# A change to a kernel

A Trainium2 kernel in Tile. Each change is traced through the code before it is run; then its result is given, and at the end why.

## The inputs

From the reference program:

~~~python
D_MODEL = 1024
BATCH = 1
SEQ = 512
DEPTH = 1
MIX_WIDTH = D_MODEL
RET_HEADS = 4
RET_DK = MIX_WIDTH // (2 * RET_HEADS)
RET_DV = MIX_WIDTH // (2 * RET_HEADS)
RET_WIDTH = RET_HEADS * RET_DV
RET_CHUNK = 128
DIFF_HEADS = 4
DIFF_DQK = MIX_WIDTH // (4 * DIFF_HEADS)
DIFF_DV = 2 * DIFF_DQK
DIFF_WIDTH = DIFF_HEADS * DIFF_DV
Q_BLOCK = 128
IN_SPLITS = [RET_HEADS * RET_DK, RET_HEADS * RET_DK, RET_WIDTH, RET_WIDTH,
             DIFF_HEADS * 2 * DIFF_DQK, DIFF_HEADS * 2 * DIFF_DQK, DIFF_WIDTH]
IN_COLS = sum(IN_SPLITS)
IN_OFFSETS = [int(o) for o in np.cumsum(IN_SPLITS)[:-1]]
PEER_HEADS = 8
PEER_TOPK = 16
N_KEYS = 128
N_EXPERTS = N_KEYS * N_KEYS
PEER_DQ = 256
PEER_TOKEN_BLOCK = 128
RMS_EPS = 1e-6
NEG_INF = -1e30
CHUNK = 64
EPS = 1e-6
N_HEADS_A = 8
N_KV_A = 2
HEAD_DIM = 64
ROT_DIM = HEAD_DIM // 4
ROPE_THETA = 500000.0
N_IDX_HEADS = 8
IDX_DIM = 32
IDX_ROT_DIM = IDX_DIM // 4
TOPK_MAX = 256
WIDTH_A = N_HEADS_A * HEAD_DIM
N_POOL_GROUPS = 4
def setup_inputs(seed=0):
    out = dict(first_inputs(seed))
    for name, value in second_inputs(seed + 1).items():
        if name != "x":
            out[name + "_2"] = value
    return out
def setup_inputs(seed=0):
    import zlib
    import numpy as np
    out = dict(_drawn_inputs(seed))
    spreads = {}
    factors = {'diff_lambda': 6.481,
     'diff_subln_g': 3.642,
     'norm_ffn_g': 3.312,
     'norm_g_2': 5.734,
     'merge_bias_2': 8.0,
     'q_norm_g_2': 8.0,
     'k_norm_g_2': 8.0}
    for name, (base, spread) in spreads.items():
        noise = np.random.default_rng([zlib.crc32(name.encode()), seed]).standard_normal(out[name].shape)
        drawn = base * np.exp(spread * noise) if base else spread * noise
        out[name] = __import__('jax').numpy.asarray(drawn.astype(out[name].dtype))
    for name, factor in factors.items():
        out[name] = (out[name] * factor).astype(out[name].dtype)
    return out
~~~

## The kernel

This version passes the check below. Parts that the changes do not touch are left out, as marked.

~~~python
from contextlib import ExitStack
import numpy as np
import concourse.bass as bass
import concourse.tile as tile
from concourse import mybir
F32 = mybir.dt.float32
F32R = mybir.dt.float32r
BF16 = mybir.dt.bfloat16
F16 = mybir.dt.float16
I32 = mybir.dt.int32
U32 = mybir.dt.uint32
AF = mybir.ActivationFunctionType
OP = mybir.AluOpType
AX = mybir.AxisListType
P = 128
D = 1024
T = 512
NT = T // P
EPS = 1e-6
NEG = -1e30
GONE = -3e38
TWO_PI = 2.0 * np.pi
LI = 0.8 - 0.6 * float(np.exp(-0.0))
def shape_constants():
    r = np.arange(P, dtype=np.float64)
    d = np.arange(T, dtype=np.float64)
    parts = {"ident": np.eye(P)}
# ... lines 28 to 34 left out
    dist = r[:, None] - (d[None, :] - (T - P))
    parts["ali"] = np.where(dist >= 0, -dist, NEG)
    parts["row"] = np.tile(np.arange(float(P)), (P, 1))
    half = r // 64
    parts["blk"] = np.where(half[None, :] <= half[:, None], 0.0, NEG)
    parts["iota"] = np.tile(np.arange(16.0), (P, 1))
    fa = np.float32(500000.0) ** (-np.arange(8, dtype=np.float32) / np.float32(8))
    fi = np.float32(500000.0) ** (-np.arange(4, dtype=np.float32) / np.float32(4))
    parts["freq"] = np.tile(np.concatenate([fa, fi]).astype(np.float32), (P, 1))
    cnt = np.stack([1.0 / np.minimum(np.arange(16) + 1, w) for w in (2, 4, 8, 16)])
    parts["icnt"] = np.tile(cnt.reshape(1, -1), (P, 1))
    at, out = {}, []
    n = 0
    for k, v in parts.items():
        v = np.asarray(v, np.float32)
        at[k] = (n, v.shape[1])
        n += v.shape[1]
        out.append(v)
    return np.ascontiguousarray(np.concatenate(out, axis=1)), at
def bcast_rows(ap, n):
    return bass.AP(tensor=ap.tensor, offset=ap.offset, ap=[[0, P], [1, n]])
class Net:
    def __init__(self, tc, ctx, a, const_at, dbg=None):
        self.tc, self.nc, self.ctx, self.a = tc, tc.nc, ctx, a
        self.dbg = dbg or {}
        self.const_at = const_at
        nc = self.nc
        pool = lambda name, bufs=1, **k: ctx.enter_context(tc.tile_pool(name=name, bufs=bufs, **k))
# ... lines 63 to 66 left out
        self.ident = self.const(self.keep, "ident")
        self.xs, self.ei, self.gw, self.s = {}, {}, {}, {}
        self.xd = [self.dram.tile([P, D], F32, name=f"xd{t}") for t in range(NT)]
        self.xnd = {t: self.dram.tile([P, D], F32, name=f"xnd{t}") for t in GATHER}
        self.half = self.keep.tile([P, 16], F32, name="half")
        nc.gpsimd.memset(self.half, -0.5)
        self.turn = 0
        self.whole = True
    def load(self, pool, ts, src):
        for t in ts:
            xt = pool.tile([P, D], F32, name=f"x{t % 3}")
            self.nc.sync.dma_start(xt, src(t))
            self.xs[t] = xt
    def const(self, pool, name):
        o, n = self.const_at[name]
        t = pool.tile([P, n], F32, name="c_" + name)
        self.nc.sync.dma_start(t, self.a["consts"][:, o:o + n])
        return t
    def row(self, pool, ap, n, name, **k):
        t = pool.tile([P, n], F32, name=name, **k)
        self.nc.sync.dma_start(t, bcast_rows(ap, n))
        return t
    def show(self, name, ap, idx=None):
        if name in self.dbg:
            o = self.a["dbg_" + name]
            self.nc.sync.dma_start(o if idx is None else o[idx], ap)
    def acc(self):
        return self.ps.tile([P, 512], F32, name="acc", bufs=4)
    def sc(self):
        return self.ps.tile([P, 512], F32, name="sc", bufs=2)
    def sa(self, i):
        return self.acc() if i % 2 else self.sc()
    def tr(self):
        return self.ps.tile([P, 4, P], F32, name="tr", bufs=2)
    def split(self, hi, lo, src, eng=None):
        self.nc.scalar.activation(hi, src, AF.Copy)
        (eng or self.nc.vector).tensor_tensor(lo, src, hi.bitcast(F32), OP.subtract)
    def rstd(self, ss, n, width):
        nc = self.nc
        ms = self.wk.tile([P, 16], F32, name="ms", bufs=3)
        nc.vector.tensor_scalar(ms[:, :n], ss, 1.0 / width, EPS, op0=OP.mult, op1=OP.add)
        r = self.wk.tile([P, 16], F32, name="rstd", bufs=3)
        nc.gpsimd.tensor_tensor(r[:, :n], ms[:, :n], self.half[:, :n], OP.pow)
        return r
    def norm(self, out, x, g, scratch=None):
        nc = self.nc
        ss = self.wk.tile([P, 1], F32, name="ss", bufs=3)
        nc.scalar.activation(out if scratch is None else scratch, x, AF.Square, accum_out=ss)
        r = self.rstd(ss, 1, D)
        nc.vector.scalar_tensor_tensor(out, x, r[:, :1], g, op0=OP.mult, op1=OP.mult)
    def tsplit(self, hl, src, k0, i, bank=None):
        nc = self.nc
        for j in range(0, src.shape[1] // P, 4):
            p = (bank or self.tr)()
            for c in range(4):
                nc.tensor.transpose(p[:, c, :], src[:, (j + c) * P:(j + c + 1) * P], self.ident)
            at = (slice(None), slice(k0 + j, k0 + j + 4), slice(i * P, (i + 1) * P))
            if len(hl) == 1:
                nc.scalar.activation(hl[0][at], p, AF.Copy)
            else:
                self.split(hl[0][at], hl[1][at], p)
    def pair(self, n):
        if n == 1 and self.whole:
            return self.tp.tile([P, 8, P], F32, name="Tall"),
        hi = self.tp.tile([P, 8, n * P], F32R, name="Thi", padded_shape=[P, 8, self.tpn * P])
        lo = self.tp.tile([P, 8, n * P], F32R, name="Tlo", padded_shape=[P, 8, self.tpn * P])
        return hi, lo
    def weights(self, w, c0, n, nk, whole=False):
        nc = self.nc
        v = lambda b: b[:, :2 * n].rearrange("p (a n) -> p a n", a=2)
        for kk in range(0, nk, 2):
            raw = v(self.ws.tile([P, D], F32, name="raw", bufs=self.nraw))
            nc.sync.dma_start(raw, w[kk * P:(kk + 2) * P, c0:c0 + n].rearrange("(a p) n -> p a n", p=P))
            parts = [raw]
            if not whole:
                parts = [v(self.ws.tile([P, D], F32R, name=x, bufs=3)) for x in ("whi", "wlo")]
                self.turn += 1
                self.split(*parts, raw, nc.gpsimd if self.turn % self.lo_of[1] < self.lo_of[0] else None)
            for i in range(2):
                yield kk + i, [x[:, i, :] for x in parts]
    @staticmethod
    def passes(x, w):
        if len(x) == 1:
            return [(x[0], w[0])]
        return [(x[0], w[0]), (x[0], w[1]), (x[1], w[0])]
    def proj(self, hl, w, c0, n, nk, ntile, evac, k0=0):
        ps = [self.acc() for _ in range(ntile)]
        for k, parts in self.weights(w, c0, n, nk, len(hl) == 1):
            for i in range(ntile):
                ws = self.passes([x[:, k0 + k, i * P:(i + 1) * P] for x in hl], parts)
                for q, (x, y) in enumerate(ws):
                    self.nc.tensor.matmul(ps[i][:, :n], x, y, start=k == 0 and q == 0,
                                          stop=k == nk - 1 and q == len(ws) - 1)
        for i in range(ntile):
            evac(i, ps[i][:, :n])
    def projT(self, hl, w, c0, ntile, dst, scales, pool):
        nc = self.nc
        ncol = ntile * P
        if ntile == 1 and len(hl) == 2:
            def evac(i, p):
                t = pool.tile([P, 512], F32, name="pjt")
                nc.scalar.activation(t, p, AF.Copy)
                q = self.tr()
                for c in range(4):
                    nc.tensor.transpose(q[:, c, :], t[:, c * P:(c + 1) * P], self.ident)
                if len(set(scales)) == 1:
                    nc.scalar.activation(dst, q, AF.Copy, scale=scales[0])
                else:
                    for c in range(4):
                        nc.scalar.activation(dst[:, c, :], q[:, c, :], AF.Copy, scale=scales[c])
            self.proj(hl, w, c0, 512, 8, 1, evac)
            return
        ps = [self.acc() for _ in range(4)]
        for k, parts in self.weights(w, c0, 512, 8, len(hl) == 1):
            for c in range(4):
                ws = self.passes([x[:, c * P:(c + 1) * P] for x in parts], [x[:, k, :] for x in hl])
                for q, (x, y) in enumerate(ws):
                    nc.tensor.matmul(ps[c][:, :ncol], x, y, start=k == 0 and q == 0, stop=k == 7 and q == len(ws) - 1)
        for c in range(4):
            nc.scalar.activation(dst[:, c, :], ps[c][:, :ncol], AF.Copy, scale=scales[c])
    def mixer_setup(self, pool):
# ... lines 188 to 190 left out
        self.rkT = pool.tile([P, 4, T], F32, name="rkT")
        self.dkT = pool.tile([P, 4, T], F32, name="dkT")
        self.rv = pool.tile([P, NT, 512], F32, name="rv")
        self.dv = pool.tile([P, NT, 512], F32, name="dv")
        gs = self.row(pool, a["diff_subln_g"], P, "g_sub")
        nc.vector.tensor_scalar(gs, gs, 1.0 - LI, None, op0=OP.mult)
        self.gs = gs
        lam = pool.tile([P, 4], F32, name="lam")
        with self.tc.tile_pool(name="lp", bufs=1) as lpp:
            lp = self.row(lpp, a["diff_lambda"], 256, "lp")
            scr = lpp.tile([P, 64], F32, name="scr")
            for i in range(2):
# ... lines 203 to 207 left out
        nc.vector.tensor_tensor(lam[:, 1:2], lam[:, 3:4], lam[:, 2:3], OP.subtract)
        nc.vector.tensor_scalar(lam[:, 1:2], lam[:, 1:2], -LI, None, op0=OP.add)
        self.lam = lam
    def mixer(self, ts):
# ... lines 212 to 214 left out
        t0 = ts[0]
        cols = slice(t0 * P, (t0 + n) * P)
        slopes = [2.0 ** (-8.0 * (h + 1) / 4) for h in range(4)]
        hl = self.pair(n)
        self.load(self.xe, ts, lambda t: self.a["x"][0, t * P:(t + 1) * P, :])
        g = self.row(self.hn, self.a["norm_mix_g"], D, "grow")
        for i, t in enumerate(ts):
            h = self.hn.tile([P, D], F32, name="h")
            self.norm(h, self.xs[t], g)
            self.tsplit(hl, h, 0, i)
        with tc.tile_pool(name="mq", bufs=1) as mq, tc.tile_pool(name="mw", bufs=2) as mw:
            dqT = mq.tile([P, 4, n * P], F32, name="dqT")
            mix = mq.tile([P, n, D], F32, name="mixed")
            def put(dst, i0=0, f=AF.Copy):
                return lambda i, p: nc.scalar.activation(dst[:, i0 + i, :], p, f)
# ... lines 230 to 233 left out
            def front(i, t, h):
                w_ = (t + 1) * P
                pe = []
                sm = mw.tile([P, 2], F32, name="sm", bufs=3)
# ... lines 238 to 247 left out
            def back(i, t, h):
                if h == 0:
                    heads[0] = mw.tile([P, 512], F32, name="heads", bufs=1)
                aT = self.transposed(mw, soft.pop((i, h)), t + 1)
                o = self.sc()
                for j in range(t + 1):
                    nc.tensor.matmul(o[:, 0:P], aT[:, j, :], self.dv[:, j, h * P:(h + 1) * P], start=j == 0, stop=j == t)
                nc.scalar.activation(heads[0][:, h * P:(h + 1) * P], o[:, 0:P], AF.Copy)
                if h == 3:
                    self.headnorm(heads[0], lambda h: self.gs, mix[:, i, 512:1024])
            self.staged([(i, t, h) for i, t in enumerate(ts) for h in range(4)], front, back)
            qT = mq.tile([P, 4, n * P], F32, name="rqT")
            sg = mq.tile([P, n, 512], F32, name="sg")
# ... lines 261 to 265 left out
            for i, t in enumerate(ts):
# ... lines 267 to 269 left out
                for h in range(4):
# ... lines 271 to 274 left out
                    pt = mw.tile([P, w_], F32, name="PT", padded_shape=[P, T])
# ... lines 276 to 282 left out
            for c in (0, 512):
                def add(i, p):
                    x = self.xs[ts[i]][:, c:c + 512]
                    nc.vector.tensor_tensor(x, p, x, OP.add)
# ... lines 287 to 289 left out
    def expo(self, pool, s, bias, n, sm, name, scale=1.0, bufs=2):
        nc = self.nc
        e = pool.tile([P, n], F32, name=name, padded_shape=[P, T], bufs=bufs)
        mx = pool.tile([P, 1], F32, name="mx", bufs=4)
        nc.vector.tensor_tensor_reduce(e, s, bias, -scale, -GONE, OP.add, OP.min, accum_out=mx)
        nc.scalar.activation(e, e, AF.Exp, bias=mx, scale=-1.0, accum_out=sm)
        return e
    def transposed(self, pool, src, n):
        nc = self.nc
        p = self.tr()
        for j in range(n):
            nc.tensor.transpose(p[:, j, :], src[:, j * P:(j + 1) * P], self.ident)
        t = pool.tile([P, n, P], F32, name="aT", padded_shape=[P, 4, P])
        nc.scalar.activation(t, p[:, :n, :], AF.Copy)
        return t
    def headnorm(self, o, scale, dst):
        nc = self.nc
        ss = self.wk.tile([P, 4], F32, name="hss", bufs=3)
        for h in range(4):
            s = slice(h * P, (h + 1) * P)
            nc.scalar.activation(dst[:, s], o[:, s], AF.Square, accum_out=ss[:, h:h + 1])
        r = self.rstd(ss, 4, P)
        for h in range(4):
            s = slice(h * P, (h + 1) * P)
            nc.vector.scalar_tensor_tensor(dst[:, s], o[:, s], r[:, h:h + 1], scale(h), op0=OP.mult, op1=OP.mult)
    def top16(self, lists):
        nc = self.nc
        for r in (slice(0, 8), slice(8, 16)):
            for v, ix, src in lists:
                nc.vector.max(v[:, r], src)
            for v, ix, src in lists:
                nc.vector.max_index(ix[:, r], v[:, r], src)
            if r.start == 0:
                for v, ix, src in lists:
                    nc.vector.match_replace(src, v[:, r], src, GONE)
    def select_setup(self, pool):
        nc = self.nc
        iota = self.const(pool, "iota")
        self.iota = self.keep.tile([P, 16], BF16, name="iotab")
        nc.vector.tensor_copy(self.iota, iota)
        self.skT = pool.tile([P, 16, P], F32, name="skT")
        with self.tc.tile_pool(name="skp", bufs=2) as skp:
            for j in range(0, 16, 4):
                sk = skp.tile([P, 4, P], F32, name="sk")
# ... lines 334 to 338 left out
    def scores(self, ts, sp, sw):
# ... lines 340 to 343 left out
        for i, t in enumerate(ts):
            xn = sw.tile([P, D], F32, name="xnt", bufs=1)
            self.norm(xn, self.xs[t], g)
            self.tsplit(hl, xn, 0, i)
            if t in GATHER:
                nc.sync.dma_start(self.xnd[t], xn)
            nc.sync.dma_start(self.xd[t], self.xs[t])
        for t in ts:
            st = sp.tile([P, 16, P], F32, name=f"s{t}", bufs=1)
            self.s[t] = st
        for b in range(4):
            qT = sw.tile([P, 4, n * P], F32, name="pqT")
            self.projT(hl, a["peer_wq"][0], b * 512, n, qT, [1.0] * 4, sw)
            for i, t in enumerate(ts):
                p = self.sc()
                for j in range(4):
                    nc.tensor.matmul(p[:, j * P:(j + 1) * P], qT[:, j, i * P:(i + 1) * P],
                                     self.skT[:, 4 * b + j, :], start=True, stop=True)
                nc.scalar.activation(self.s[t][:, 4 * b:4 * b + 4, :].rearrange("p a b -> p (a b)"), p, AF.Copy)
        return hl
    def select(self, t, sw, idx):
        nc = self.nc
        full = [P, 8, 16, 16]
        flat = lambda x: x.rearrange("p a b -> p (a b)")
        v = sw.tile([P, 8, 2, 16], F32, name="v")
        ix = sw.tile([P, 8, 2, 16], U32, name="ix")
        self.top16([(v[:, h, q, :], ix[:, h, q, :], self.s[t][:, 2 * h + q, :]) for h in range(8) for q in range(2)])
        cand = sw.tile([P, 8, 136], F32, name="cand", bufs=1)
        nc.vector.tensor_tensor(cand[:, :, 0:128].rearrange("p h (a b) -> p h a b", b=16),
                                v[:, :, 0, 0:8, None].to_broadcast([P, 8, 8, 16]),
                                v[:, :, 1, None, :].to_broadcast([P, 8, 8, 16]), OP.add)
        nc.vector.tensor_tensor(cand[:, :, 128:136], v[:, :, 0, 8:16],
                                v[:, :, 1, 0:1].to_broadcast([P, 8, 8]), OP.add)
        cv = sw.tile([P, 8, 16], F32, name="cv")
        ci = sw.tile([P, 8, 16], U32, name="ci")
        self.top16([(cv[:, h, :], ci[:, h, :], cand[:, h]) for h in range(8)])
        ixb = sw.tile([P, 8, 2, 16], BF16, name="ixb", bufs=1)
        nc.vector.tensor_copy(ixb, ix)
        cu = sw.tile([P, 3, 8, 16], U32, name="cu", bufs=1)
# ... lines 383 to 385 left out
        cf = sw.tile([P, 3, 8, 16], F32, name="cf", bufs=1)
        nc.vector.tensor_copy(cf, cu)
        ab = sw.tile([P, 2, 8, 16], BF16, name="ab", bufs=1)
        d = sw.tile([P, 8, 16], F32, name="d", bufs=1)
        nc.vector.scalar_tensor_tensor(flat(d), flat(cf[:, 2]), -120.0, flat(cf[:, 0]), op0=OP.add, op1=OP.subtract)
        nc.vector.scalar_tensor_tensor(flat(d), flat(cf[:, 2]), 127.5, flat(d), op0=OP.is_gt, op1=OP.mult)
        nc.vector.tensor_tensor(ab[:, 0], cf[:, 0], d, OP.add)
        nc.vector.scalar_tensor_tensor(flat(ab[:, 1]), flat(cf[:, 2]), 127.5, flat(cf[:, 1]), op0=OP.is_lt, op1=OP.mult)
        fnd = sw.tile([P, 3, 8, 16], F32, name="fnd", bufs=2)
        for q in range(2):
            oh = sw.tile([P, 8, 16, 16], BF16, name="oh", bufs=1)
            nc.vector.tensor_tensor(oh, ab[:, q, :, :, None].to_broadcast(full),
                                    self.iota[:, None, None, :].to_broadcast(full), OP.is_equal)
            nc.vector.tensor_tensor(oh, oh, ixb[:, :, q, None, :].to_broadcast(full), OP.mult)
            nc.vector.tensor_reduce(fnd[:, q], oh, AX.X, OP.add)
        gw = self.ga.tile([P, 8, 16], F32, name=f"gw{t}", bufs=1) if t in GATHER else fnd[:, 2]
        sm = sw.tile([P, 8], F32, name="gsm")
        f3 = [P, 8, 16]
        nc.vector.tensor_tensor(gw, cv, cv[:, :, 0:1].to_broadcast(f3), OP.subtract)
        nc.scalar.activation(gw, gw, AF.Exp)
        nc.vector.tensor_reduce(sm, gw, AX.X, OP.add)
        nc.vector.reciprocal(sm, sm)
        nc.vector.tensor_tensor(gw, gw, sm[:, :, None].to_broadcast(f3), OP.mult)
        self.show("gw", flat(gw), slice(t * P, (t + 1) * P))
        if t in GATHER:
            ei = self.ga.tile([P, P], I32, name=f"ei{t}", bufs=1)
            nc.vector.scalar_tensor_tensor(ei, flat(fnd[:, 0]), 128.0, flat(fnd[:, 1]), op0=OP.mult, op1=OP.add)
            self.ei[t], self.gw[t] = ei, flat(gw)
        else:
            p = self.wide()
            for j in range(3):
                nc.tensor.transpose(p[:, j, :], flat(fnd[:, j]), self.ident)
            o = DENSE.index(t) * P
            nc.scalar.activation(idx[:, 0:3, o:o + P], p[:, 0:3, :], AF.Copy)
            nc.scalar.activation(idx[:, 3, o:o + P], p[:, 0, :], AF.Copy, scale=-1.0)
            nc.scalar.activation(idx[:, 4, o:o + P], p[:, 2, :], AF.Copy, scale=-1.0)
    def gather(self, t, hold):
        nc, a = self.nc, self.a
        ei, gw = self.ei[t], self.gw[t]
        act = self.ga.tile([P, P], F32, name="act")
        xn = self.ga.tile([P, D], F32, name="gx", bufs=1)
        nc.sync.dma_start(xn, self.xnd[t])
        for k in range(P):
            r = self.fetch(a["peer_u"][0], ei, k, k >= hold)
            nc.vector.scalar_tensor_tensor(r, r, 1.0, xn, op0=OP.mult, op1=OP.mult, accum_out=act[:, k:k + 1])
        nc.scalar.activation(act, act, AF.Gelu)
        nc.vector.tensor_tensor(act, act, gw, OP.mult)
        x = self.ga.tile([P, D], F32, name="gx", bufs=1)
        nc.sync.dma_start(x, self.xd[t])
        for k in range(P):
            r = self.fetch(a["peer_v"][0], ei, k, P + k >= hold)
            nc.vector.scalar_tensor_tensor(x, r, act[:, k:k + 1], x, op0=OP.mult, op1=OP.add)
        nc.sync.dma_start(self.xd[t], x)
        self.show("x2", x, slice(t * P, (t + 1) * P))
    def fetch(self, src, ei, k, hold):
        r = self.ga.tile([P, D], F32, name="rows", bufs=ROWS)
        with self.tc.issue_after(self.mark) if hold else ExitStack():
            self.nc.gpsimd.indirect_dma_start(out=r, out_offset=None, in_=src,
                                              in_offset=bass.IndirectOffsetOnAxis(ap=ei[:, k:k + 1], axis=0))
        return r
    def spread(self, idx, sa, sb, gb):
        nc = self.nc
        row = self.const(gb, "row")
        for t in range(0, sa.shape[2], 4):
            p = self.acc()
            for i in range(4):
                u = t + i
                i1, i2, g, mi1, mg = (idx[:, q, u:u + 1] for q in range(5))
                B = gb.tile([P, P], F32, name="B", bufs=AB)
                A = gb.tile([P, P], F32, name="A", bufs=AB)
                (nc.gpsimd if u % BP[1] < BP[0] else nc.vector).tensor_scalar(B, row, i2, None, op0=OP.is_equal)
                if u % AA[1] < AA[0]:
                    nc.scalar.activation(A, row, AF.Abs, bias=mi1)
                    nc.scalar.activation(A, A, AF.Relu, bias=g, scale=mg)
                else:
                    nc.vector.tensor_scalar(A, row, i1, g, op0=OP.is_equal, op1=OP.mult)
                self.last = nc.tensor.matmul(p[:, i * P:(i + 1) * P], B, A, start=True, stop=True)
            g = p.rearrange("p (t a) -> p a t", t=4)
            d = sa[:, :, t:t + 4]
            nc.vector.tensor_tensor(d, d, g[:, 0:EARLY, :], OP.mult)
            nc.scalar.activation(sb[:, :, t:t + 4], g[:, EARLY:, :], AF.Copy)
            if t == HOLD:
                self.sb_last = sb[:, 0, t:t + 1]
                self.hold(gb)
    def wide(self):
        return self.ps.tile([P, 4, P], F32, name="acc", bufs=4)
    def up(self, e, hl, nt, dst, pool, half, bank=None):
# ... lines 473 to 475 left out
        u = self.st.tile([P, D], F32, name="raw", bufs=RAW)
        nc.sync.dma_start(u, self.a["peer_u"][0, e * P:(e + 1) * P, :])
        h = self.sc()
        for f in range(2):
            uh = pool.tile([P, 4, P], F32R, name="uh", bufs=half)
            ul = pool.tile([P, 4, P], F32R, name="ul", bufs=half)
# ... lines 482 to 488 left out
    def hold(self, gb):
        t = gb.tile([P, 1], F32, name="held")
        self.mark = self.nc.gpsimd.tensor_copy(t, self.sb_last).ins
    def early(self, e, hl, nt, du):
        w = du.tile([P, nt], F32, name="w", bufs=WX)
        self.up(e, hl, nt, w, du, HALF)
        return w
    def dense(self, ts, hl, sa, sb, du, dn, ahead):
        nc, a = self.nc, self.a
        n = len(ts)
        nt = n * P
        mm = nc.tensor.matmul
        slot = lambda e: sa[:, e, :] if e < EARLY else sb[:, e - EARLY, :]
        def later(e, w=None):
            nc.vector.tensor_tensor(slot(e), slot(e), w or self.early(e, hl, nt, du), OP.mult)
        V = {}
        def vp(e):
            v = self.st.tile([P, D], F32, name="raw", bufs=RAW)
            nc.sync.dma_start(v, a["peer_v"][0, e * P:(e + 1) * P, :])
            V[e] = []
            for c in range(2):
                vh = dn.tile([P, 512], F32R, name="vh", bufs=VH)
                vl = dn.tile([P, 512], F32R, name="vl", bufs=VH)
                self.split(vh, vl, v[:, c * 512:(c + 1) * 512], nc.gpsimd if e % VLO[1] < VLO[0] else None)
                V[e].append((vh, vl))
        def op(e):
            wh = dn.tile([P, nt], F32R, name="wh")
            wl = dn.tile([P, nt], F32R, name="wl")
            self.split(wh, wl, slot(e))
            for c, (vh, vl) in enumerate(V.pop(e)):
                for i in range(n):
                    s = slice(i * P, (i + 1) * P)
                    mm(o[i][c], wh[:, s], vh, start=e == 0, stop=False)
                    mm(o[i][c], wh[:, s], vl, start=False, stop=False)
                    mm(o[i][c], wl[:, s], vh, start=False, stop=e == P - 1)
        o = [[self.acc() for _ in range(2)] for _ in range(n)]
        for e, w in enumerate(ahead):
            later(EARLY + e, w)
        done = EARLY + len(ahead)
        vp(0)
        for e in range(P):
            if e + 1 < P:
                vp(e + 1)
            op(e)
            while done < P and done - EARLY - len(ahead) < (e + 1) * (P - EARLY - len(ahead)) / LASTUP:
                later(done)
                done += 1
        for i, t in enumerate(ts):
            x = self.st.tile([P, D], F32, name="raw", bufs=RAW)
            nc.sync.dma_start(x, self.xd[t])
            for c in range(2):
                h = x[:, c * 512:(c + 1) * 512]
                nc.vector.tensor_tensor(h, o[i][c], h, OP.add)
            nc.sync.dma_start(self.xd[t], x)
            self.show("x2", x, slice(t * P, (t + 1) * P))
    def rope_tables(self, pool):
        nc, a = self.nc, self.a
        pi = pool.tile([P, NT], I32, name="pi")
        nc.sync.dma_start(pi, a["positions_2"][0].rearrange("(n p) -> p n", p=P))
        freq = self.const(pool, "freq")
        pf = pool.tile([P, NT], F32, name="pf")
        nc.vector.tensor_copy(pf, pi)
        full = [P, NT, 12]
        ang = pool.tile(full, F32, name="ang")
        nc.vector.tensor_tensor(ang, pf[:, :, None].to_broadcast(full), freq[:, None, :].to_broadcast(full), OP.mult)
        k = pool.tile(full, F32, name="kk")
        magic = 1.5 * 2.0 ** 23
        nc.vector.tensor_scalar(k, ang, 1.0 / TWO_PI, magic, op0=OP.mult, op1=OP.add)
        nc.vector.tensor_scalar(k, k, -magic, None, op0=OP.add)
        c1 = 6.28125
        c2 = round((TWO_PI - c1) * 2 ** 19) / 2 ** 19
        c3 = TWO_PI - c1 - c2
        for c in (c1, c2, c3):
            nc.vector.scalar_tensor_tensor(ang, k, -c, ang, op0=OP.mult, op1=OP.add)
        lim = 3.1415925
        sin = pool.tile(full, F32, name="sin")
        cos = pool.tile(full, F32, name="cos")
        nc.vector.tensor_scalar(sin, ang, lim, -lim, op0=OP.min, op1=OP.max)
        nc.vector.tensor_scalar(cos, ang, float(np.pi / 2), None, op0=OP.add)
        nc.vector.tensor_scalar(k, cos, float(np.pi), -TWO_PI, op0=OP.is_gt, op1=OP.mult)
        nc.vector.tensor_tensor(cos, cos, k, OP.add)
        nc.vector.tensor_scalar(cos, cos, lim, -lim, op0=OP.min, op1=OP.max)
        nc.scalar.activation(sin, sin, AF.Sin)
        nc.scalar.activation(cos, cos, AF.Sin)
        return cos, sin
    def rope(self, pool, x, n, half, cos, sin):
        nc = self.nc
        f = [P, n, half]
        t1, t2 = x[:, :, 0:half], x[:, :, half:2 * half]
        c, s = cos[:, None, :].to_broadcast(f), sin[:, None, :].to_broadcast(f)
        w = pool.tile([P, 4, n, half], F32, name=f"rope{half}", bufs=1)
        nc.vector.tensor_tensor(w[:, 0], t1, c, OP.mult)
        nc.vector.tensor_tensor(w[:, 1], t2, s, OP.mult)
        nc.vector.tensor_tensor(w[:, 2], t1, s, OP.mult)
        nc.vector.tensor_tensor(w[:, 3], t2, c, OP.mult)
        nc.vector.tensor_tensor(t1, w[:, 0], w[:, 1], OP.subtract)
        nc.vector.tensor_tensor(t2, w[:, 2], w[:, 3], OP.add)
    def second_setup(self, pool):
        nc, a = self.nc, self.a
        self.cos, self.sin = self.rope_tables(pool)
        self.gains = [self.row(self.hn, a[x], D, x, bufs=1) for x in ("final_norm_g", "norm_g_2")]
        self.psc = self.row(pool, a["pool_scale_2"], 512, "psc")
        gqk = pool.tile([P, 2, 64], F32, name="gqk")
        nc.sync.dma_start(gqk[:, 0], bcast_rows(a["q_norm_g_2"], 64))
        nc.sync.dma_start(gqk[:, 1], bcast_rows(a["k_norm_g_2"], 64))
        nc.vector.tensor_scalar(gqk[:, 0], gqk[:, 0], 64 ** -0.5, None, op0=OP.mult)
        self.gqk = gqk
        self.blk = self.const(pool, "blk")
        self.icnt = self.const(pool, "icnt")
        self.pw = pool.tile([P, 4, P], F32, name="pw")
        nc.sync.dma_start(self.pw, a["pool_w_2"][0].rearrange("g c d -> c g d"))
        self.kT = pool.tile([P, T], F32, name="kT2")
        self.kiT = pool.tile([P, T], F32, name="kiT")
        self.vn = pool.tile([P, NT, P], F32, name="vn")
        self.tail = pool.tile([P, 4, 16], F32, name="tail")
        nc.gpsimd.memset(self.tail, 0.0)
    def second(self, ts, bp, bw):
        nc, a = self.nc, self.a
        w = a["w_in_2"][0]
        n = len(ts)
        t0 = ts[0]
        ncol = n * P
        hl = self.pair(n)
        g_fin, g_2 = self.gains
        for i, t in enumerate(ts):
            x = self.hn.tile([P, D], F32, name="x2", bufs=1)
            nc.sync.dma_start(x, self.xd[t])
            h = self.hn.tile([P, D], F32, name="h2", bufs=1)
            self.norm(x, x, g_fin, scratch=h)
            nc.sync.dma_start(self.xd[t], x)
            self.show("xf", x, slice(t * P, (t + 1) * P))
            self.norm(h, x, g_2)
            self.tsplit(hl, h, 0, i)
        wide = 16 + ncol
        qk = bp.tile([P, n, 640], F32, name="qk", padded_shape=[P, GN, 640])
        qi = bp.tile([P, n, 296], F32, name="qi", padded_shape=[P, GN, 296])
        za = bp.tile([P, n, 512], F32, name="za", padded_shape=[P, GN, 512])
        zb = bp.tile([P, n, 512], F32, name="zb", padded_shape=[P, GN, 512])
        uT = bp.tile([P, 4, wide], F32, name="uT", padded_shape=[P, 4, 16 + GN * P])
        G = bp.tile([P, n, 2 * D], F32, name="G", padded_shape=[P, GN, 2 * D])
        def put_q(i, p):
            nc.scalar.activation(qk[:, i, 0:512], p, AF.Copy)
        def put_kv(i, p):
            nc.scalar.activation(qk[:, i, 512:640], p[:, 0:128], AF.Copy)
            nc.vector.tensor_copy(self.vn[:, ts[i], :], p[:, 128:256])
            nc.vector.tensor_copy(qi[:, i, 0:20], p[:, 256:276])
        def put_qi(i, p):
            nc.scalar.activation(qi[:, i, 20:296], p, AF.Copy)
# ... lines 637 to 639 left out
        qT = bp.tile([P, 4, ncol], F32, name="qT2", padded_shape=[P, 4, GN * P])
        qiT = bp.tile([P, 2, ncol], F32, name="qiT", padded_shape=[P, 2, GN * P])
        for i, t in enumerate(ts):
            x = qk[:, i, :].rearrange("p (h d) -> p h d", d=64)
            sq = bw.tile([P, 10, 64], F32, name="qsq", bufs=1)
            nc.vector.tensor_tensor(sq, x, x, OP.mult)
            ss = bw.tile([P, 10], F32, name="qss")
            nc.vector.tensor_reduce(ss, sq, AX.X, OP.add)
            r = self.rstd(ss, 10, 64)
            nc.vector.tensor_tensor(x, x, r[:, :10, None].to_broadcast([P, 10, 64]), OP.mult)
            nc.vector.tensor_tensor(x[:, 0:8], x[:, 0:8], self.gqk[:, 0, None, :].to_broadcast([P, 8, 64]), OP.mult)
            nc.vector.tensor_tensor(x[:, 8:10], x[:, 8:10], self.gqk[:, 1, None, :].to_broadcast([P, 2, 64]), OP.mult)
            self.rope(bw, x, 10, 8, self.cos[:, t, 0:8], self.sin[:, t, 0:8])
            y = qi[:, i, 0:288].rearrange("p (h d) -> p h d", d=32)
            self.rope(bw, y, 9, 4, self.cos[:, t, 8:12], self.sin[:, t, 8:12])
            nc.vector.tensor_scalar(qi[:, i, 288:296], qi[:, i, 288:296], 1.0 / 16, None, op0=OP.mult)
            xr = bw.tile([P, 4, 2, 64], F32, name="xr", bufs=1)
            nc.gpsimd.tensor_copy(xr, x[:, 0:8].rearrange("p (g c) d -> p c g d", g=2))
            kr = bw.tile([P, 4, 32], F32, name="kr", bufs=1)
# ... lines 659 to 671 left out
        av = qk[:, :, 0:512]
        self.attend(ts, qT, qiT, qi, av, bw)
        def put_za(i, p):
            nc.scalar.activation(za[:, i, :], p, AF.Silu)
        def put_zb(i, p):
            nc.scalar.activation(zb[:, i, :], p, AF.Silu)
            nc.gpsimd.tensor_tensor(zb[:, i, :], zb[:, i, :], self.psc, OP.mult)
        self.proj(hl, w, 1064, 512, 8, n, put_za)
        nc.vector.tensor_copy(uT[:, :, 0:16], self.tail)
        self.projT(hl, w, 1576, n, uT[:, :, 16:], [1.0] * 4, bw)
        nc.vector.tensor_copy(self.tail, uT[:, :, ncol:])
        self.proj(hl, w, 2088, 512, 8, n, put_zb)
        for b in range(4):
            mb = self.row(bw, a["merge_bias_2"][0, b // 2, (b % 2) * 512:], 512, "mb", bufs=1)
            def put_g(i, p):
                d = G[:, i, b * 512:(b + 1) * 512]
                nc.vector.tensor_tensor(d, p, mb, OP.add)
                nc.scalar.activation(d, d, AF.Sigmoid)
            self.proj(hl, w, 2600 + b * 512, 512, 8, n, put_g)
        hl = self.pair(n)
        for i, t in enumerate(ts):
            nc.vector.tensor_tensor(av[:, i, :], av[:, i, :], za[:, i, :], OP.mult)
            self.show("a2", av[:, i, :], slice(t * P, (t + 1) * P))
            self.tsplit(hl, av[:, i, :], 0, i)
        pl = self.pooled(uT, t0, ncol, bw)
        for i, t in enumerate(ts):
            p = self.sc()
            for c in range(4):
                nc.tensor.matmul(p[:, c * P:(c + 1) * P], pl[:, c, i * P:(i + 1) * P], self.pw[:, c, :], start=True, stop=True)
            bv = bw.tile([P, 512], F32, name="bv", bufs=1)
            nc.vector.tensor_tensor(bv, p, zb[:, i, :], OP.mult)
            self.show("b2", bv, slice(t * P, (t + 1) * P))
            self.tsplit(hl, bv, 4, i)
        for c in (0, 512):
            def put_a(i, p):
                d = G[:, i, c:c + 512]
                nc.vector.tensor_tensor(d, p, d, OP.mult)
            def put_b(i, p):
                d, o = G[:, i, D + c:D + c + 512], G[:, i, c:c + 512]
                nc.vector.tensor_tensor(d, p, d, OP.mult)
                nc.vector.tensor_tensor(o, o, d, OP.add)
# ... lines 713 to 717 left out
        for c in (0, 512):
            def put_o(i, p):
                o = bw.tile([P, 512], F32, name="o", bufs=OB)
                nc.sync.dma_start(o, self.xd[ts[i]][:, c:c + 512])
                nc.vector.tensor_tensor(o, p, o, OP.add)
                nc.sync.dma_start(a["out"][0, ts[i] * P:(ts[i] + 1) * P, c:c + 512], o)
            self.proj(hl, a["w_out_2"][0], c, 512, 8, n, put_o)
    @staticmethod
    def staged(steps, front, back):
        for k in range(len(steps) + 1):
            if k < len(steps):
                front(*steps[k])
            if k:
                back(*steps[k - 1])
    def index(self, t, i, qiT, wi, pool):
        nc = self.nc
        n = (t + 1) * P
        if t == 0:
            return self.blk
        isc = pool.tile([P, n], F32, name="isc", padded_shape=[P, T])
        for h in range(8):
            r = slice(32 * (h % 4), 32 * (h % 4) + 32)
            s = self.sc()
            nc.tensor.matmul(s[:, :n], qiT[r, h // 4, i * P:(i + 1) * P], self.kiT[r, :n], start=True, stop=True)
            rl = pool.tile([P, n], F32, name="rl", padded_shape=[P, T])
# ... lines 743 to 745 left out
            else:
                nc.vector.scalar_tensor_tensor(isc, rl, wi[:, h:h + 1], isc, op0=OP.mult, op1=OP.add)
        nc.vector.tensor_tensor(isc[:, n - P:n], isc[:, n - P:n], self.blk, OP.add)
        for _ in range(16):
            m8 = pool.tile([P, 8], F32, name="m8")
            nc.vector.max(m8, isc)
            nc.vector.match_replace(isc, m8, isc, GONE)
        nc.vector.tensor_scalar(isc, isc, GONE / 2, NEG, op0=OP.is_gt, op1=OP.mult)
        return isc
    def attend(self, ts, qT, qiT, qi, av, pool):
        nc = self.nc
        bm = {t: self.index(t, i, qiT, qi[:, i, 288:296], pool) for i, t in enumerate(ts)}
        sums, soft = {}, {}
        def front(i, t, h):
            n = (t + 1) * P
            if h == 0:
                sums[i] = pool.tile([P, 8], F32, name="asm")
            r = slice(64 * (h // 4), 64 * (h // 4) + 64)
            s = self.sc()
            nc.tensor.matmul(s[:, :n], qT[r, h % 4, i * P:(i + 1) * P], self.kT[r, :n], start=True, stop=True)
            sm = sums[i][:, h:h + 1]
            soft[i, h] = self.expo(pool, s[:, :n], bm[t][:, :n], n, sm, "pe")
            nc.vector.reciprocal(sm, sm)
        def back(i, t, h):
            eT = self.transposed(pool, soft.pop((i, h)), t + 1)
            o = self.sc()
            for j in range(t + 1):
                nc.tensor.matmul(o[:, 0:64], eT[:, j, :], self.vn[:, j, 64 * (h // 4):64 * (h // 4) + 64],
                                 start=j == 0, stop=j == t)
            nc.scalar.activation(av[:, i, h * 64:(h + 1) * 64], o[:, 0:64], AF.Copy, scale=sums[i][:, h:h + 1])
        self.staged([(i, t, h) for i, t in enumerate(ts) for h in range(8)], front, back)
    def pooled(self, uT, t0, ncol, pool):
        nc = self.nc
        wide = 16 + ncol
        for c in range(4):
# ... lines 781 to 783 left out
            for step in range(c + 1):
                sh = 1 << step
                nx = pool.tile([P, wide], F32, name="psum_", padded_shape=[P, 16 + GN * P])
                lead += sh
                nc.vector.tensor_tensor(nx[:, lead:], cur[:, lead:], cur[:, lead - sh:wide - sh], OP.add)
                cur = nx
            if t0 == 0:
                f = pool.tile([P, 16], F32, name="pfirst")
# ... lines 792 to 794 left out
            if t0 == 0:
                nc.vector.tensor_copy(u[:, 16:32], f)
        return uT[:, :, 16:]
ROWS = 3
RAW = 3
HALF = 2
HALFE = 6
WX = 7
VH = 3
EARLY = 48
LASTUP = 120
VLO = (1, 1)
LO1 = (0, 1)
LO2 = (0, 1)
LO3 = (2, 3)
HOLD = 240
HOLDS = [256, 0]
AA = (1, 2)
BP = (1, 2)
AB = 8
DENSE = [1, 2]
GATHER = [0, 3]
WHOLE = True
OB = 1
GROUPS = [[0, 1, 2], [3]]
GN = max(len(g) for g in GROUPS)
def build(tc, a, const_at, dbg=None, parts=("mixer", "peer", "second")):
    with ExitStack() as ctx:
        n = Net(tc, ctx, a, const_at, dbg)
        pool = lambda name, bufs=1, **k: tc.tile_pool(name=name, bufs=bufs, **k)
        n.ga = ctx.enter_context(pool("ga", 2, side="right"))
        first(n, parts, pool)
        if "second" in parts:
            n.tpn, n.nraw, n.whole = GN, 3, WHOLE
            with pool("tp2") as n.tp, pool("hn2", 2) as n.hn, pool("ws2") as n.ws, pool("b2") as b2, \
                    pool("bp") as bp, pool("bw", 2) as bw:
                n.lo_of = LO3
                n.second_setup(b2)
                for ts in GROUPS:
                    n.second(ts, bp, bw)
def first(n, parts, pool):
    n.tpn, n.nraw = 3, 4
    nd = len(DENSE) * P
    with ExitStack() as right:
        with pool("xe") as n.xe, pool("tp1") as n.tp, pool("ws1") as n.ws, pool("sk") as sk:
            with pool("b1") as b1, pool("hn") as n.hn:
                n.mixer_setup(b1)
                n.lo_of = LO1
                n.mixer([0])
                n.select_setup(sk)
                with pool("sp") as sp, pool("se", 2) as se:
                    with pool("sw", 2) as sw:
                        n.scores([0], sp, sw)
                    n.select(0, se, None)
                n.lo_of = LO2
                n.mixer([1, 2, 3])
            hd = right.enter_context(pool("hd", side="right"))
            dh = [hd.tile([P, 8, nd], F32R, name=f"dh{i}") for i in range(2)]
            n.st = right.enter_context(pool("st", side="right"))
            picks = right.enter_context(ExitStack())
            idx = picks.enter_context(pool("idx", side="right")).tile([P, 5, nd], F32, name="idx")
            keys = ExitStack()
            late = keys.enter_context(pool("late", side="right"))
            se = keys.enter_context(pool("se", side="right"))
            with pool("sw", 2) as sw:
                hl = n.scores([1, 2, 3], late, sw)
            for d, h in zip(dh, hl):
                n.nc.gpsimd.tensor_copy(d, h[:, :, 0:nd])
        with pool("sa") as sap:
            sa = sap.tile([P, EARLY, nd], F32, name="sa")
            with pool("ue") as ue:
                for e in range(EARLY):
                    n.up(e, dh, nd, sa[:, e, :], ue, HALFE, n.wide if e % 2 else None)
                for t in DENSE + [3]:
                    n.select(t, se, idx)
            keys.close()
            with pool("sb") as sbp:
                sb = sbp.tile([P, P - EARLY, nd], F32, name="sb")
                with pool("du") as du:
                    with pool("gb", 2) as gb:
                        ahead = [n.early(EARLY + i, dh, nd, du) for i in range(WX)]
                        n.spread(idx, sa, sb, gb)
                    picks.close()
                    with pool("dn", 2) as dn:
                        n.dense(DENSE, dh, sa, sb, du, dn, ahead)
        for t, hold in zip(GATHER, HOLDS):
            n.gather(t, hold)
_INS = ["x", "norm_mix_g", "w_in", "diff_lambda", "diff_subln_g", "w_out", "norm_ffn_g", "peer_wq", "peer_subkeys",
        "peer_u", "peer_v", "final_norm_g", "positions_2", "norm_g_2", "w_in_2", "merge_bias_2", "q_norm_g_2",
        "k_norm_g_2", "pool_w_2", "pool_scale_2", "w_branch_a_2", "w_branch_b_2", "w_out_2"]
def kernel(**inputs):
    import concourse.bacc as _bacc
    from concourse.bass_utils import run_bass_kernel_spmd as _run
    nc = _bacc.Bacc("TRN2", target_bir_lowering=False, num_devices=1)
    consts, const_at = shape_constants()
    arrays, a = {}, {}
    for name in _INS:
        v = np.ascontiguousarray(inputs[name])
        arrays["in_" + name] = v
        a[name] = nc.dram_tensor("in_" + name, v.shape, mybir.dt.from_np(v.dtype), kind="ExternalInput").ap()
    arrays["consts"] = consts
    a["consts"] = nc.dram_tensor("consts", consts.shape, F32, kind="ExternalInput").ap()
    a["out"] = nc.dram_tensor("out", (1, T, D), F32, kind="ExternalOutput").ap()
    with tile.TileContext(nc, schedule_with_timeline_sim=True) as tc:
        build(tc, a, const_at)
    r = _run(nc, [arrays], core_ids=[0])
    return r.results[0]["out"]
~~~

## The check

Each version is built for the chip and then run in the instruction-level simulator with its race detector on. The run must end, and the outputs must be finite and agree with the reference within bounds. A version can fail by a data race, a semaphore race, a deadlock, NaN or inf, wrong values, a read of memory that it has not written, or a refusal by the build. The simulator fills memory that was never written with NaN and refuses most reads of bytes that still belong to an earlier tile. Tile gives a tile its slot at its first write; tiles of one tag take their slots in the order in which the code first writes them, while other ready work may be reordered; a deadlock over slots is found when the kernel is built.

## Change 1, to the kernel above

~~~diff
--- before.py
+++ after.py
@@ -127,7 +127,7 @@
                 self.split(hl[0][at], hl[1][at], p)
     def pair(self, n):
         if n == 1 and self.whole:
-            return self.tp.tile([P, 8, P], F32, name="Tall"),
+            return self.tp.tile([P, 8, P], F32, name="Thi", padded_shape=[P, 8, self.tpn * P]),
         hi = self.tp.tile([P, 8, n * P], F32R, name="Thi", padded_shape=[P, 8, self.tpn * P])
         lo = self.tp.tile([P, 8, n * P], F32R, name="Tlo", padded_shape=[P, 8, self.tpn * P])
         return hi, lo
@@ -533,14 +533,17 @@
             while done < P and done - EARLY - len(ahead) < (e + 1) * (P - EARLY - len(ahead)) / LASTUP:
                 later(done)
                 done += 1
+        return o
+    def finish(self, ts, o):
+        nc = self.nc
         for i, t in enumerate(ts):
-            x = self.st.tile([P, D], F32, name="raw", bufs=RAW)
+            x = self.hn.tile([P, D], F32, name="x2")
             nc.sync.dma_start(x, self.xd[t])
             for c in range(2):
                 h = x[:, c * 512:(c + 1) * 512]
                 nc.vector.tensor_tensor(h, o[i][c], h, OP.add)
-            nc.sync.dma_start(self.xd[t], x)
             self.show("x2", x, slice(t * P, (t + 1) * P))
+            self.xs[t] = x
     def rope_tables(self, pool):
         nc, a = self.nc, self.a
         pi = pool.tile([P, NT], I32, name="pi")
@@ -586,7 +589,7 @@
     def second_setup(self, pool):
         nc, a = self.nc, self.a
         self.cos, self.sin = self.rope_tables(pool)
-        self.gains = [self.row(self.hn, a[x], D, x, bufs=1) for x in ("final_norm_g", "norm_g_2")]
+        self.gains = [self.row(pool, a[x], D, x, bufs=1) for x in ("final_norm_g", "norm_g_2")]
         self.psc = self.row(pool, a["pool_scale_2"], 512, "psc")
         gqk = pool.tile([P, 2, 64], F32, name="gqk")
         nc.sync.dma_start(gqk[:, 0], bcast_rows(a["q_norm_g_2"], 64))
@@ -611,8 +614,10 @@
         hl = self.pair(n)
         g_fin, g_2 = self.gains
         for i, t in enumerate(ts):
-            x = self.hn.tile([P, D], F32, name="x2", bufs=1)
-            nc.sync.dma_start(x, self.xd[t])
+            x = self.xs.pop(t, None)
+            if x is None:
+                x = self.hn.tile([P, D], F32, name="x2")
+                nc.sync.dma_start(x, self.xd[t])
             h = self.hn.tile([P, D], F32, name="h2", bufs=1)
             self.norm(x, x, g_fin, scratch=h)
             nc.sync.dma_start(self.xd[t], x)
@@ -818,21 +823,22 @@
 OB = 1
 GROUPS = [[0, 1, 2], [3]]
 GN = max(len(g) for g in GROUPS)
-def build(tc, a, const_at, dbg=None, parts=("mixer", "peer", "second")):
+def build(tc, a, const_at, dbg=None):
     with ExitStack() as ctx:
         n = Net(tc, ctx, a, const_at, dbg)
         pool = lambda name, bufs=1, **k: tc.tile_pool(name=name, bufs=bufs, **k)
         n.ga = ctx.enter_context(pool("ga", 2, side="right"))
-        first(n, parts, pool)
-        if "second" in parts:
-            n.tpn, n.nraw, n.whole = GN, 3, WHOLE
-            with pool("tp2") as n.tp, pool("hn2", 2) as n.hn, pool("ws2") as n.ws, pool("b2") as b2, \
-                    pool("bp") as bp, pool("bw", 2) as bw:
-                n.lo_of = LO3
-                n.second_setup(b2)
-                for ts in GROUPS:
-                    n.second(ts, bp, bw)
-def first(n, parts, pool):
+        o = first(n, pool)
+        n.tpn, n.nraw, n.whole, n.lo_of, n.xs = GN, 3, WHOLE, LO3, {}
+        with pool("tp2") as n.tp, pool("hn2", 2) as n.hn, pool("ws2") as n.ws, pool("b2") as b2, \
+                pool("bp") as bp, pool("bw", 2) as bw:
+            for t, hold in zip(GATHER, HOLDS):
+                n.gather(t, hold)
+            n.second_setup(b2)
+            n.finish(DENSE, o)
+            for ts in GROUPS:
+                n.second(ts, bp, bw)
+def first(n, pool):
     n.tpn, n.nraw = 3, 4
     nd = len(DENSE) * P
     with ExitStack() as right:
@@ -876,9 +882,8 @@
                         n.spread(idx, sa, sb, gb)
                     picks.close()
                     with pool("dn", 2) as dn:
-                        n.dense(DENSE, dh, sa, sb, du, dn, ahead)
-        for t, hold in zip(GATHER, HOLDS):
-            n.gather(t, hold)
+                        o = n.dense(DENSE, dh, sa, sb, du, dn, ahead)
+    return o
 _INS = ["x", "norm_mix_g", "w_in", "diff_lambda", "diff_subln_g", "w_out", "norm_ffn_g", "peer_wq", "peer_subkeys",
         "peer_u", "peer_v", "final_norm_g", "positions_2", "norm_g_2", "w_in_2", "merge_bias_2", "q_norm_g_2",
         "k_norm_g_2", "pool_w_2", "pool_scale_2", "w_branch_a_2", "w_branch_b_2", "w_out_2"]
~~~

### Trace

1. The hunks in order.
- `pair`: the single-tile case moves from tag `Tall` to tag `Thi`, padded to `self.tpn * P`.
- `dense`: ends with `return o`. The evacuation becomes `finish`, which takes `x` from `self.hn` under `x2` instead of `raw` in `st`, drops the store to `xd`, and leaves `self.xs[t] = x`.
- `second_setup`: the two gains move from `self.hn` to `pool` (b2).
- `second`: `x = self.xs.pop(t, None)`. Only when that is None is an `x2` tile taken and loaded. `bufs=1` is gone.
- `build`: `parts` is dropped. `n.xs` is reset to `{}`, the part-two pools open, then both gathers, `second_setup`, `finish(DENSE, o)` and the groups follow.
- `first`: returns `o` and no longer gathers.

2. `pair`. Does the F32 tile fit the slot of the F32R tiles of the same tag? Both dtypes have 4 bytes, and both shapes pad to 8 * 3 * 128 * 4 = 12288 bytes with tpn = 3; GN is also 3. `len(hl) == 1` still selects the single pass, since the trailing comma keeps a one-tuple. In `second([3])` the first `hl` is last read by the merge projection, and the second `pair(1)` is first written by `tsplit` after that in program order, so one slot serves both in turn. The slot sharing holds.

3. `return o`. `o = [[self.acc() for _ in range(2)] for _ in range(n)]` with n = 2 gives four `acc` tiles, and `acc` has `bufs=4`, so all four slots stay held until `finish`. Does anything between ask for an `acc`? `gather` uses `fetch`, vector ops, one Gelu and DMAs. `second_setup` loads rows and builds the rope tables without a matmul. `finish` reads `o[i][c]` for i = 0, 1 and c = 0, 1. The next `acc` is asked for by a `proj` in `second`, after those reads. The pool `ps` is made in a left-out line of `__init__`, though `self.ps` is used in both halves of the network. The four held banks block nobody.

4. `finish` operands. `nc.vector.tensor_tensor(h, o[i][c], h, OP.add)` takes one PSUM input and one SBUF input and writes SBUF; the Trainium skill's PSUM page allows VectorE at most one PSUM tensor input, and this has exactly one. The `x` bytes come from `xd[1]` and `xd[2]`, written in `scores([1, 2, 3])` by `nc.sync.dma_start(self.xd[t], self.xs[t])`. Every byte has a writer before its reader.

5. The dropped store to `xd` in `finish`. Does a later reader need the pre-norm value there? `second` holds that value in the tile, norms it in place, and stores `nc.sync.dma_start(self.xd[t], x)`. `put_o` reads `xd` after that store. The gathers touch `xd[0]` and `xd[3]` only. No reader misses the removed store.

6. Space. In tp2 the separate `Tall` (4096 bytes) disappears. In hn2, 2 * 4096 bytes of gains leave for b2, and `x2` goes from one buffer to two, +4096. The sum over the part-two pools is 0, so the build has no new space to refuse.

7. `self.row(pool, a[x], D, x, bufs=1)` passes `bufs` through `**k` to `pool.tile`, as the signature `def row(self, pool, ap, n, name, **k)` permits. The two names differ, so the tags differ, and the gains live as long as b2.

8. The `x2` tag. hn2 opens as `pool("hn2", 2)`, and neither `x2` line gives `bufs`, so there are two slots. The tiles in order of first write:
- first: `finish`, i = 0, t = 1, by the DMA from `xd[1]`;
- second: `finish`, i = 1, t = 2, by the DMA from `xd[2]`;
- third: `second([0, 1, 2])`, i = 0, t = 0.

For t = 0 `self.xs.pop(0, None)` returns None: `n.xs` was reset to `{}` and `finish` stored keys 1 and 2 only. So the third tile is really asked for, with both slots occupied. Which accesses must end before a slot is free?

9. The tile of t = 1 is still read in `second` at i = 1: by `self.norm(x, x, g_fin, scratch=h)`, by the store to `xd[1]`, and by `self.norm(h, x, g_2)`. Its release depends on all of those. The tile of t = 2 has the same readers at i = 2. Neither slot is free before the work of i = 1 or i = 2 has run.

10. Could the scheduler run i = 1 ahead of i = 0, since ready work may be reordered? The first instruction of `norm` is `nc.scalar.activation(out if scratch is None else scratch, x, AF.Square, accum_out=ss)`, whose output is `h`. That is `self.hn.tile([P, D], F32, name="h2", bufs=1)`: one slot, with tiles first written in code order. The `h2` of t = 1 comes after the `h2` of t = 0. The first write of the `h2` of t = 0 is the Square of the `x2` of t = 0, which cannot start before that tile has been loaded.

11. The chain closed up: the load of `x2` for t = 0 needs a slot; the slot needs the last reads of `x2` for t = 1 or t = 2; those reads need the `h2` of t = 1, or of t = 2 behind it; the single `h2` slot passes first through t = 0; and t = 0 needs its `x2`. That is a cycle, and no timing opens it. In the earlier version each trip loaded its own `x2` and finished with it before the next, so one buffer was enough; now two tiles are carried in while a third is wanted ahead of them.

12. Is there another way out of the cycle? `ss` has `bufs=3`, but its order also begins with t = 0 in this loop. `finish` itself needs only two slots and ends. `second([3])` would need one more tile, after everything in the first group. No other line releases an `x2`.

13. Gathers inside the new pools. `ga` is opened first in `build` and stays open. `self.mark` was set in `spread`, and `issue_after(self.mark)` still names an earlier instruction. `HOLDS = [256, 0]` pairs with `GATHER = [0, 3]` as before. The store to `xd[0]` precedes the load in `second` through the DRAM tile `xd`. This move adds no cycle of its own.

14. Weighing. The tag merge, held PSUM banks, operand rules, space, dropped store and moved gathers all close. The one fault is the three `x2` tiles over two slots, tied to the one-slot `h2`; it is certain on every schedule and is met while the build allocates slots, before any value is computed. The left-out lines of `mixer`, `scores` and `second` do not touch `x2` or `h2` in the load loop, which is printed whole. The forecast is a deadlock over slots, found when the kernel is built.

Verdict before the run: it deadlocks (chance of passing: 4 in 100).

### Result

The version deadlocked.

~~~text
DeadlockException: Deadlock detected!
Tile x2_17581 (needed by I-17582, InstDMACopy from kernel.py::620) is waiting for a slot of tag 'x2' (without tag= or offset=, a tile's tag is its name) of pool 'hn2' (bufs=2); all of that tag's slots are held by x2_17571, x2_17575.
Tile mb_19138 (needed by I-19139, InstDMACopy from kernel.py::87) is waiting for a slot of tag 'mb' (without tag= or offset=, a tile's tag is its name) of pool 'bw' (bufs=1); all of that tag's slots are held by mb_19031.
Tile whi_17756 (needed by I-17758, InstActivation from kernel.py::102) is waiting for a slot of tag 'whi' (without tag= or offset=, a tile's tag is its name) of pool 'ws2' (bufs=3); all of that tag's slots are held by whi_17684, whi_17708, whi_17732.
Tile raw_17832 (needed by I-17833, InstDMACopy from kernel.py::139) is waiting for a slot of tag 'raw' (without tag= or offset=, a tile's tag is its name) of pool 'ws2' (bufs=3); all of that tag's slots are held by raw_17754, raw_17784, raw_17808.
If the tiles on a line above must be live at the same time, raise bufs= for their tag or give some of them another tag.
  line 903, in kernel: with tile.TileContext(nc, schedule_with_timeline_sim=True) as tc:
~~~

## Trying a fix

Steps 8 to 11 found this: x2_17581, wanted by the DMA at line 620, is the tile of t = 0, and x2_17571 and x2_17575 are those of `finish`. A repair can let a carried tile be normed first; reordering the loop needs no third 4096-byte buffer.

~~~diff
--- before.py
+++ after.py
@@ -614,5 +614,5 @@
         hl = self.pair(n)
         g_fin, g_2 = self.gains
-        for i, t in enumerate(ts):
+        for i, t in sorted(enumerate(ts), key=lambda it: it[1] not in self.xs):
             x = self.xs.pop(t, None)
             if x is None:
~~~

The stable sort visits t = 1, 2, 0, so `h2` and `ss` pass through the carried tiles first, and the `x2` of t = 0 takes the slot that t = 1 frees. Each `i` stays paired with its `t`, so `tsplit` fills the same columns. The waits on `mb`, `whi` and `raw` should clear as followers. No space is added. The remaining risk is a fault in the moved gathers or held `acc` banks that the deadlock hid. Chance of passing: 88 in 100.

The patched version passed the check.

The run confirms that norming the carried tiles first breaks the cycle, and that no second fault sat in the moved gathers or the held `acc` banks; the patched version was not run on a chip. The patch cures the fault and keeps the whole change. It gives up the early load of t = 0, which now waits for the last use of the `x2` of t = 1. A third `x2` buffer would be another place; its room is not proven.

## Why change 1 failed

The case turns on the rule in the check's description: a tile takes its slot at its first write, and tiles of one tag do so in the order in which the code writes them. Before the change, `second` was the only place that took an `x2` from hn2, and each trip used its own tile before the next trip's load, so the order of `x2` and the order of `h2` agreed.

The trace in hindsight. Steps 8 to 11 decided it, and they hold. Recounted, step 2's 12288 bytes hold, and so does step 6's sum of 0: −4096 for `Tall`, −8192 and +8192 for the gains, +4096 for `x2`. The deadlocked build did not settle steps 2 to 5 and 13. The patched version keeps the `Thi` merge, the four held `acc` tiles, the missing store, the gains in b2 and the gathers in the new pools, and it passed, so those doubts close there. Steps 2 and 3 touched left-out lines of `second` and `__init__`, without deciding anything.

To carry over. When tiles are made ahead of a loop that also takes tiles of the same tag, count those live before the first trip against `bufs`, and check whether another tag inside the loop, such as `h2`, forces the first trip to go ahead of the trips that would release them. The first writes of one tag keep code order however many slots it has, so a one-slot tag is not required for this.
